# A change to a kernel

A Trainium2 kernel in raw Bass for eight cores. Each change is traced through the code before it is run; then its result is given, and at the end why.

## The inputs

From the reference program:

~~~python
D_MODEL = 1024
BATCH = 1
SEQ = 512
DEPTH = 1
N_META = 16
CHUNK = 64
PAD = CHUNK - N_META
M_HEADS = 4
R_HEADS = 4
HEAD_DIM = D_MODEL // (M_HEADS + R_HEADS)
M_WIDTH = M_HEADS * HEAD_DIM
R_WIDTH = R_HEADS * HEAD_DIM
MIX_WIDTH = M_WIDTH + R_WIDTH
PROJ_WIDTH = 4 * M_WIDTH + 4 * R_WIDTH + 2 * M_HEADS
PEER_HEADS = 8
PEER_KEYS = 128
PEER_EXPERTS = PEER_KEYS * PEER_KEYS
PEER_TOPK = 16
PEER_QDIM = 256
PEER_TOKEN_BLOCK = 256
ROPE_BASE = 10000.0
EPS = 1e-6
kernel_name = "hymba_mlstm_retnet_peer_block"
F32 = jnp.float32
_drawn_inputs = setup_inputs
def setup_inputs(seed: int = 0) -> dict:
    key = jax.random.key(seed)
    ks = jax.random.split(key, 16)
    nrm = jax.random.normal
    x = nrm(ks[0], (BATCH, SEQ, D_MODEL), F32)
    meta_tokens = nrm(ks[1], (N_META, D_MODEL), F32)
    norm1_w = 1.0 + 0.01 * nrm(ks[2], (DEPTH, D_MODEL), F32)
    w_in = nrm(ks[3], (DEPTH, D_MODEL, PROJ_WIDTH), F32) * D_MODEL ** -0.5
    i_bias = 0.1 * nrm(ks[4], (DEPTH, M_HEADS), F32)
    f_bias = jnp.linspace(3.0, 6.0, M_HEADS, dtype=F32)[None, :] + 0.01 * nrm(ks[5], (DEPTH, M_HEADS), F32)
    gate_bias = jnp.concatenate([i_bias, f_bias], axis=-1)
    m_norm_w = 1.0 + 0.01 * nrm(ks[6], (DEPTH, M_WIDTH), F32)
    r_norm_w = 1.0 + 0.01 * nrm(ks[7], (DEPTH, R_WIDTH), F32)
    w_out = nrm(ks[8], (DEPTH, MIX_WIDTH, D_MODEL), F32) * MIX_WIDTH ** -0.5
    norm2_w = 1.0 + 0.01 * nrm(ks[9], (DEPTH, D_MODEL), F32)
    peer_w_query = nrm(ks[10], (DEPTH, D_MODEL, PEER_HEADS * PEER_QDIM), F32) * D_MODEL ** -0.5
    peer_sub_keys = nrm(ks[11], (DEPTH, 2, PEER_KEYS, PEER_QDIM // 2), F32) * (PEER_QDIM // 2) ** -0.5
    peer_w_down = nrm(ks[12], (DEPTH, PEER_EXPERTS, D_MODEL), F32) * D_MODEL ** -0.5
    peer_w_up = nrm(ks[13], (DEPTH, PEER_EXPERTS, D_MODEL), F32) * PEER_HEADS ** -0.5
    final_norm_w = 1.0 + 0.01 * nrm(ks[14], (D_MODEL,), F32)
    return {"x": x, "meta_tokens": meta_tokens, "norm1_w": norm1_w, "w_in": w_in,
            "gate_bias": gate_bias, "m_norm_w": m_norm_w, "r_norm_w": r_norm_w, "w_out": w_out,
            "norm2_w": norm2_w, "peer_w_query": peer_w_query, "peer_sub_keys": peer_sub_keys,
            "peer_w_down": peer_w_down, "peer_w_up": peer_w_up, "final_norm_w": final_norm_w}
def setup_inputs(seed=0):
    import zlib
    import numpy as np
    out = dict(_drawn_inputs(seed))
    spreads = {}
    factors = {'m_norm_w': 23.843, 'r_norm_w': 41.726, 'norm2_w': 21.29, 'final_norm_w': 33.123}
    for name, (base, spread) in spreads.items():
        noise = np.random.default_rng([zlib.crc32(name.encode()), seed]).standard_normal(out[name].shape)
        drawn = base * np.exp(spread * noise) if base else spread * noise
        out[name] = __import__('jax').numpy.asarray(drawn.astype(out[name].dtype))
    for name, factor in factors.items():
        out[name] = (out[name] * factor).astype(out[name].dtype)
    return out
~~~

## The kernel

This version passes the check below. Parts that the changes do not touch are left out, as marked.

~~~python
import math
from contextlib import ExitStack
import concourse.bass as bass
from concourse import mybir
F32 = mybir.dt.float32
F32R = mybir.dt.float32r
F16 = mybir.dt.float16
BF16 = mybir.dt.bfloat16
U32 = mybir.dt.uint32
ALU = mybir.AluOpType
ACT = mybir.ActivationFunctionType
AX = mybir.AxisListType
CORES = 8
P = 128
D = 1024
KD = D // P
SEQ = 512
META = 16
PAD = 16
TOK = PAD + META + SEQ
NQ = SEQ // CORES
MH, RH = 4, 4
NH = MH + RH
HQ = MH * NQ
PH = 8
PAIRS = PH // 2
TOPK = 16
TOP8 = 8
NKEY = 128
EPS = 1e-6
# ... lines 31 to 33 left out
KT = len(ROWS)
# ... lines 35 to 41 left out
S_AT = [(7, 0), (4, 0), (4, HQ), (5, 0), (5, HQ)]
S_ORDER = [1, 2, 3, 4, 0]
KHALF = TOK // 2
NORM_OF = [KT - 1] + list(range(KT - 1))
F_ROW = 32
G_ROWS = 2 * F_ROW
G_FIRST = TOK // 2
RING = 6
# ... lines 50 to 56 stand in the diff
C_IOTA = C_MASK + 2 * NQ
# ... lines 58 to 72 stand in the diff
    with ctx:
        def sb(name, shape, dt=F32, scope=ctx):
            return scope.enter_context(nc.sbuf_tensor(name, shape, dt))
        def sem(name):
            return ctx.enter_context(nc.semaphore(name))
        def share_place(name, *groups):
            made, most = [], 0
            for group in groups:
                with ExitStack() as region:
                    made += [sb(n, shape, dt, region) for n, shape, dt in group]
                most = max(most, sum(math.prod(shape[1:]) * (2 if dt in (F16, BF16) else 4) for n, shape, dt in group))
            sb(name, [P, -(-most // 4)])
            return made
        raw = sb("raw", [P, RING, D])
        ident = sb("ident", [P, P])
        consts = sb("consts", [P, C_END])
        keys_t = sb("keys_t", [P, 2, NKEY])
        head_gain = sb("head_gain", [P, NH])
        sums = sb("sums", [P, 16])
# ... lines 92 to 100 stand in the diff
            with ExitStack() as region:
                xf = sb("xf", [P, KT, D], scope=region)
# ... lines 103 to 106 left out
            with ExitStack() as region:
                with ExitStack() as inner:
                    natural = sb("natural", [P, 2, MH, P], scope=inner)
# ... lines 110 to 116 left out
                pm_h = sb("pm_h", [P, KT, HQ], F32R, region)
                pm_l = sb("pm_l", [P, KT, HQ], F32R, region)
# ... lines 119 to 139 stand in the diff
        tv = sb("tv", [P, TOPK])
        ti = sb("ti", [P, TOPK], U32)
# ... lines 142 to 145 left out
        expd = sb("expd", [P, PAIRS, TOPK])
        den = sb("den", [P, PAIRS, 2])
# ... lines 148 to 159 stand in the diff
        qrot = sb("qrot", [P, HQ])
        tmp = sb("tmp", [P, 2, HQ])
# ... lines 162 to 164 left out
        hx = sb("hx", [P, 2, HQ])
        hsq = sb("hsq", [P, 2, HQ])
        ps = ctx.enter_context(nc.psum_tensor("ps", [P, 8, 512], F32))
        x_loaded = [sem(f"x_loaded{t}") for t in range(KT)]
        w_loaded = [sem(f"w_loaded{u}") for u in range(RING)]
# ... lines 170 to 177 stand in the diff
        wg_hi, wg_lo, g_mm, g_an, g_ln, g_u, g_fl, bc_done = (sem(n) for n in ("wg_hi", "wg_lo", "g_mm", "g_an", "g_ln", "g_u", "g_fl", "bc_done"))
        ones_ready, d_pre, d_exp, d_mask, floor_ready = (sem(n) for n in ("ones_ready", "d_pre", "d_exp", "d_mask", "floor_ready"))
        q_ready, qp_done, qp_hi, qp_lo, rot_ready = (sem(n) for n in ("q_ready", "qp_done", "qp_hi", "qp_lo", "rot_ready"))
        s_done, p_ready, p_hi, p_lo, sr_done, pr_ready, pr_hi, pr_lo = (sem(n) for n in ("s_done", "p_ready", "p_hi", "p_lo", "sr_done", "pr_ready", "pr_hi", "pr_lo"))
# ... lines 182 to 195 stand in the diff
        def norm_banks(n):
            b = 2 * (n % 2)
            return ps[:, b:b + 2, :].rearrange("p b (k c) -> p (b k) c", c=P)
        def own_twice(b):
            ks = slice(b * KD // 2, (b + 1) * KD // 2)
            return xq[:, ks, :, :], norm_banks(0)[:, ks, OWN0:OWN0 + NQ].unsqueeze(2).broadcast_to([P, KD // 2, 2, NQ])
        def tile_cols(t):
            return slice(T0[t], T0[t] + ROWS[t])
# ... lines 204 to 219 stand in the diff
            return ap[:, 2 * b:2 * b + 2, :].rearrange("p k n -> p (k n)")
        @block.sync
        def _(sp):
            def load_block(b):
                n = ring_use(b)
                if n >= RING:
# ... lines 226 to 232 stand in the diff
                sp.dma_start(raw[:, n % RING, :], w_blocks[b, :, :]).then_inc(w_loaded[n % RING], 16)
            def load_tokens(t):
                sp.dma_start(xf[0:ROWS[t], t, :], x_keys[tile_cols(t), :]).then_inc(x_loaded[t], 16)
# ... lines 236 to 261 left out
            sp.dma_start(fgain[:, :], final_gain).then_inc(res_loaded, 16)
            for b in range(B_OM + RING, B_VR + 2):
                load_block(b)
            sp.wait_ge(den_done, 1)
# ... lines 266 to 278 stand in the diff
        @block.gpsimd
        def _(pool):
# ... lines 281 to 298 left out
            nc.gpsimd.tensor_copy(xo[:, :, 1, :], xt_l[:, :, OWN].bitcast(F32)).then_inc(xo_ready, 1)
            pool.wait_ge(d_exp, 2)
            last = prob[:, KT - 1, :]
            nc.gpsimd.affine_select(out=per_head(last), in_=per_head(last), compare_op=ALU.is_ge, fill=0.0, base=OWN0,
# ... lines 303 to 315 stand in the diff
                    pool.wait_ge(routed, 2 * i + k // TOP8 + 1)
                if n >= GRING:
                    pool.wait_ge(added, n - GRING + 1)
# ... lines 319 to 322 left out
        def _(act):
            own = [0]
            def link(ins):
                own[0] += 1
                ins.then_inc(act_step, 1)
                act.wait_ge(act_step, own[0])
# ... lines 329 to 342 left out
            def once(ap):
                return ap.rearrange("p (h q) -> p h q", q=2 * NQ)[:, :, 0:NQ]
# ... lines 345 to 406 left out
            def high_weights(*js):
                for j in js:
                    b = B_OM + j
# ... lines 410 to 427 stand in the diff
                high_weights(j + 1)
                copy_rows(g, 1)
# ... lines 430 to 457 left out
            rows_and_weights(2, 12)
            act.wait_ge(folded, 3)
# ... lines 460 to 520 stand in the diff
            def expert_diagonal(i, k):
# ... lines 522 to 526 left out
                if n >= DRING:
# ... lines 528 to 537 stand in the diff
                    if 1 <= i < PAIRS - 1 and k == 2:
# ... lines 539 to 545 stand in the diff
            act.wait_ge(f_dve, 1)
            nc.scalar.dma_start(out[:, 512:D], hg[NQ:P, 0:512]).then_inc(stored, 16)
        @block.vector
        def _(dve):
            own = [0]
# ... lines 551 to 555 left out
            def link(ins):
                step(ins)
                behind()
# ... lines 559 to 646 left out
            def weigh_scores(weights, ready):
                for t in S_ORDER:
                    bank, at = S_AT[t]
                    r = ROWS[t]
                    ins = nc.vector.scalar_tensor_tensor(prob[0:r, t, :], ps[0:r, bank, at:at + HQ], SCALE, weights[0:r, t, :], ALU.mult, ALU.mult)
# ... lines 652 to 658 left out
            def low_pa(g, b):
                dve.wait_ge(pa_hi, 4 * g + b + 1)
                low, bank = bank_tiles(b, 1)
                high, _ = bank_tiles(b, 0)
                nc.vector.tensor_tensor(low, bank, high.bitcast(F32), ALU.subtract).then_inc(pa_lo, 1)
            def low_weights(j):
                dve.wait_ge(w_hi, j + 1)
                nc.vector.tensor_tensor(split_place(j)[:, 1, :], raw[:, (B_OM + j) % RING, :], split_place(j)[:, 0, :].bitcast(F32),
# ... lines 667 to 673 stand in the diff
                dve.wait_ge(mean_done, g + 1)
                nc.vector.tensor_tensor(hx[:, g, :], hx[:, g, :], ps[:, 4 + g, 0:HQ], ALU.subtract).then_inc(xc_ready, 1)
                dve.wait_ge(xc_ready, g + 1)
                scale = gains(0) if g == 0 else per_head(og[:, 1, :])
                step(nc.vector.tensor_tensor(per_head(tmp[:, g, :]), per_head(hx[:, g, :]), scale, ALU.mult))
# ... lines 679 to 691 stand in the diff
            weigh_scores(prob, p_ready)
# ... lines 693 to 731 left out
            dve.wait_ge(o_ready, 2)
# ... lines 733 to 760 stand in the diff
                par = i % 2
                first, second = slice(0, TOP8), slice(TOP8, TOPK)
# ... lines 763 to 801 left out
            def dot(i, k):
                n = gather_at(i, k)
                dve.wait_ge(gathered[n % GRING], 16 * (n // GRING + 1))
                nc.vector.scalar_tensor_tensor(rows[:, n % GRING, 0, :], rows[:, n % GRING, 0, :], 1.0, hg[:, :], ALU.mult, ALU.mult,
                                               accum_out=dots[:, i, k:k + 1]).then_inc(dotted, 1)
            def gate_mask(i):
# ... lines 808 to 810 left out
                if i >= 2:
                    dve.wait_ge(diag_ready, (i - 1) * TOPK)
# ... lines 813 to 828 stand in the diff
                    if i < PAIRS - 1 and k == (2 if i == 0 else 5):
# ... lines 830 to 835 left out
        def _(pe):
            def three(out_ap, stat, mov, first=True, last=True):
                for i, (s_, m_) in enumerate(((stat[0], mov[0]), (stat[0], mov[1]), (stat[1], mov[0]))):
                    ins = nc.tensor.matmul(out_ap, s_, m_, start=first and i == 0, stop=last and i == 2)
# ... lines 840 to 845 stand in the diff
                pe.wait_ge(w_loaded[n % RING], 16 * (n // RING + 1))
                return raw[:, n % RING, :]
# ... lines 848 to 984 left out
            def mean(g):
                pe.wait_ge(x_ready, g + 1)
                nc.tensor.matmul(ps[:, 4 + g, 0:HQ], consts[:, C_MEAN:C_MEAN + P], hx[:, g, :], start=True, stop=True).then_inc(mean_done, 1)
            def variance(g):
                pe.wait_ge(sq_ready, g + 1)
                nc.tensor.matmul(ps[:, 4 + g, HQ:2 * HQ], consts[:, C_MEAN:C_MEAN + P], hsq[:, g, :], start=True, stop=True).then_inc(var_done, 1)
# ... lines 991 to 1015 left out
                fold(1, 4, 0)
# ... lines 1017 to 1119 stand in the diff
            nc.tensor.matmul(ps[:, 7, 0:1], consts[:, C_MASK:C_MASK + 2 * NQ], sums[:, KT + 2:KT + 3], start=True, stop=True).then_inc(y_summed, 1)
def shape_constants(np):
    f32 = np.float32
    consts = np.zeros((P, C_END), f32)
    half = P // 2
# ... lines 1125 to 1129 left out
    ret = np.zeros((P, KT, RH, NQ), f32)
# ... lines 1131 to 1135 left out
    gate_consts, rope = [], []
# ... lines 1137 to 1148 left out
        rope.append(np.stack([np.cos(ang), sin], axis=1).astype(f32))
    return consts, ret.reshape(P, KT, HQ), gate_consts, rope
def kernel(x, meta_tokens, norm1_w, w_in, gate_bias, m_norm_w, r_norm_w, w_out, norm2_w,
# ... lines 1152 to 1155 left out
    def columns(w):
        w = np.asarray(w)
        n = w.shape[1] // P
        return w.reshape(KD, P, n, P).transpose(2, 1, 0, 3).reshape(n, P, D)
    def gate_rows(g):
        rows = np.zeros(g.shape[:-1] + (G_ROWS,), g.dtype)
        rows[..., :MH] = g[..., :MH]
        rows[..., F_ROW:F_ROW + MH] = g[..., MH:]
        return rows
    w_in0 = np.asarray(w_in)[0]
# ... lines 1166 to 1173 stand in the diff
        "w_gates": gate_rows(w_in0[:, 4 * (MH + RH) * P:]).reshape(KD, P, G_ROWS).transpose(1, 0, 2),
# ... lines 1175 to 1181 stand in the diff
        "consts": consts,
        "ret": ret,
# ... lines 1184 to 1188 left out
    for c in range(CORES):
        front = np.zeros((PAD + NQ * (CORES - 1 - c), D), x0.dtype)
# ... lines 1191 to 1197 stand in the diff
    out = nc.dram_tensor("out_dram", (NQ, D), F32, kind="ExternalOutput").ap()
    mixer_peer_kernel(nc, *(args["in_" + n] for n in (
# ... lines 1200 to 1203 left out
~~~

## The check

Each version is built for the chip and then run in the instruction-level simulator with its race detector on. The run must end, and the outputs must be finite and agree with the reference within bounds. A version can fail by a data race, a semaphore race, a deadlock, NaN or inf, wrong values, a read of memory that it has not written, or a refusal by the build. The simulator fills memory that was never written with NaN and refuses most reads of bytes that still belong to an earlier tile. The race detector takes semaphore waits and drains, with what follows from them, as order. Queue order serves between TensorE's matmuls and transposes, except in the row-tile case below; on another engine it does not order a compute instruction's write after an earlier compute instruction's read, whatever the distance. It also counts as data races, when nothing orders them, two engines on one PSUM bank and 32-partition quadrant, reads included; two matmuls from different row tiles of one tiling mode into one bank and quadrant; and two Pool instructions in which different Q7 cores both read or both write the same 16 partitions, the cores being counted from each operand's start partition. A wait on an engine's compute instruction covers its earlier compute instructions. Most reads of SBUF or PSUM bytes last written under another tensor's name are refused, padding included.

## Change 1, to the kernel above

~~~diff
--- before.py
+++ after.py
@@ -50,7 +50,6 @@
 B_QM, B_QR, B_KM, B_KR, B_OM, B_VM, B_OR, B_VR, B_WO = range(0, 36, 4)
 B_PQ = B_WO + NH
 B_END = B_PQ + 4 * PAIRS
-MIXED = 4
 SPLITS = 4
 C_MEAN, C_ONE = 0, P
 C_MASK = 2 * P
@@ -58,15 +57,16 @@
 C_END = C_IOTA + TOPK
 GRING = 9
 DRING = 4
+LATE = range(B_PQ - 2, B_PQ)
 FIRST = range(B_PQ, B_PQ + 4)
 FINAL = range(FIRST.stop + RING, B_END)
-FIRST_SLOT = 10
+FIRST_SLOT = 14
 def gather_at(i, k):
     return i * TOPK + k
 def blocks_used(b):
-    return b + 1 if b < B_KR else b + 1 - (FIRST.stop - B_KR)
+    return b + 1 if b < B_KR else b + 1 - (B_WO - B_KR)
 def ring_use(b):
-    return b if b < B_PQ else None if b in FIRST or b in FINAL else b - len(FIRST)
+    return b if b < LATE.start else None if b in LATE or b in FIRST or b in FINAL else b - len(LATE) - len(FIRST)
 def mixer_peer_kernel(nc, x_keys, x_own_in, w_blocks, w_gates, gate_bias, head_gains, gain1_in, gain2_in, final_gain,
                       keys_in, ident_in, consts_in, gate_consts, rope_in, ret_in, w_experts, out):
     ctx = ExitStack()
@@ -92,9 +92,9 @@
         rstd = sb("rstd", [P, 8])
         xt_h, xt_l, w_split, pq_final = share_place("xt_place", [("xt_h", [P, KD, TOK], F32R), ("xt_l", [P, KD, TOK], F32R)],
                                                     [("w_split", [P, SPLITS, 2, D], F32R)], [("pq_final", [P, len(FINAL), D], F32)])
-        wk_h, wk_l, gain2, h_res, hg, fgain = share_place(
+        wk_h, wk_l, gain2, h_res, h_gained, fgain, hg = share_place(
             "wk_place", [("wk_h", [P, 2, D], F32R), ("wk_l", [P, 2, D], F32R)],
-            [("gain2", [P, D], F32), ("h_res", [P, D], F32), ("hg", [P, D], F32), ("fgain", [P, D // 2], F32)])
+            [(n, [P, D // 2], F32) for n in ("gain2", "h_res", "h_gained", "fgain")] + [("hg", [P, D], F32)])
         with ExitStack() as mixer_rows:
             xn_h = sb("xn_h", [P, KT, D], F32R, mixer_rows)
             xn_l = sb("xn_l", [P, KT, D], F32R, mixer_rows)
@@ -119,21 +119,18 @@
         with ExitStack() as region:
             rows = sb("rows", [P, GRING, 2, D], scope=region)
         with ExitStack() as region:
-            wo_split = sb("wo_split", [P, MH, 2, D], F32R, region)
+            wo_late = sb("wo_late", [P, len(LATE), D], scope=region)
         with ExitStack() as region:
-            sb("before_split", [P, FIRST_SLOT, D], scope=region)
-            pq_split = sb("pq_split", [P, 2, len(FIRST), D], F32R, region)
-        with ExitStack() as region:
-            sb("before_first", [P, FIRST_SLOT + len(FIRST), D], scope=region)
+            sb("before_first", [P, FIRST_SLOT, D], scope=region)
             pq_first = sb("pq_first", [P, len(FIRST), D], scope=region)
         sb("row_place", [P, 2 * KT * D + max(4 * TOK + 5 * KT * HQ, (KT + 2) * D + 3 * KD * G_ROWS)])
-        (qp_h, qp_l, paT, gmask, diag, junk2, qx, sc, sc_rest, cand, cand_rest, eq, pick, query_rows) = share_place(
+        (qp_h, qp_l, paT, gmask, diag, junk2, query_rows, qx, sc, sc_rest, cand, cand_rest, eq, pick) = share_place(
             "qp_place", [("qp_h", [P, KD, HQ], F32R), ("qp_l", [P, KD, HQ], F32R)],
             [("paT", [P, KD, MH, 2, NQ], F32R)],
-            [("gmask", [P, 2, TOPK, NQ], F32), ("diag", [P, DRING, NQ], F32), ("junk2", [P, D], BF16), ("qx", [P, 2, 2 * P], F32), ("sc", [P, 2, 2, NKEY], F32),
+            [("gmask", [P, 2, TOPK, NQ], F32), ("diag", [P, DRING, NQ], F32), ("junk2", [P, D // 2], BF16),
+             ("query_rows", [P, 2, 2 * P], F32), ("qx", [P, 2, 2 * P], F32), ("sc", [P, 2, 2, NKEY], F32),
              ("sc_rest", [P, 2, NKEY], F32), ("cand", [P, TOPK, TOPK], F32), ("cand_rest", [P, TOPK * TOPK], F32),
-             ("eq", [P, 2, 2 * TOP8, TOPK], F16), ("pick", [P, 2, 2 * TOP8, TOPK], F16)],
-            [("query_rows", [P, 2, 2, P], F32)])
+             ("eq", [P, 2, 2 * TOP8, TOPK], F16), ("pick", [P, 2, 2 * TOP8, TOPK], F16)])
         topv = sb("topv", [P, 2, TOPK])
         topi = sb("topi", [P, 2, TOPK], U32)
         topf = sb("topf", [P, 2, TOPK], F16)
@@ -148,12 +145,12 @@
         dots = sb("dots", [P, PAIRS, TOPK])
         acts = sb("acts", [P, PAIRS, TOPK])
         gates = sb("gates", [P, PAIRS, TOPK])
-        ret, y_l = share_place("ret_place", [("ret", [P, KT, HQ], F32)], [("y_l", [P, NH, 2, NQ], F32R)])
-        rope, xt2 = share_place("rope_place", [("rope", [P, 2, TOK], F32)], [("xt2", [P, KD, P], F32)])
-        xq, xo, xp = share_place("xq_place", [("xq", [P, KD, 2, NQ], F32)], [("xo", [P, KD, 2, NQ], F32R)], [("xp", [P, KD, 2, NQ], F32R)])
+        ret = sb("ret", [P, KT, HQ])
+        rope, xt2 = share_place("rope_place", [("rope", [P, 2, TOK], F32)], [("xt2", [P, KD // 2, 2, NQ], F32)])
+        xq, xo = share_place("xq_place", [("xq", [P, KD, 2, NQ], F32)], [("xo", [P, KD, 2, NQ], F32R)])
         ones_r = sb("ones_r", [P, P], F32R)
         gb = sb("gb", [G_ROWS, 1])
-        gconst, y_h = share_place("gconst_place", [("gconst", [MH, TOK + MH * P], F32)], [("y_h", [P, NH, 2, NQ], F32R)])
+        gconst, y = share_place("gconst_place", [("gconst", [MH, TOK + MH * P], F32)], [("y", [P, NH, NQ], F32)])
         own_rows = sb("own_rows", [MH, 2, NQ])
         u_col = sb("u_col", [P, KT, MH])
         qT = sb("qT", [P, 2, HQ])
@@ -170,8 +167,8 @@
         gathered = [sem(f"gathered{s}") for s in range(GRING)]
         first_loaded, wg_loaded, const_loaded, table_loaded = (sem(n) for n in ("first_loaded", "wg_loaded", "const_loaded", "table_loaded"))
         res_loaded, stored = sem("res_loaded"), sem("stored")
-        pq_loaded, xo_ready, w_hi, w_lo_pool, w_lo_dve, w_spent, nat_hi, nat_ready, folded, yh_ready = (
-            sem(n) for n in ("pq_loaded", "xo_ready", "w_hi", "w_lo_pool", "w_lo_dve", "w_spent", "nat_hi", "nat_ready", "folded", "yh_ready"))
+        pq_loaded, late_loaded, xo_ready, w_hi, w_lo_pool, w_lo_dve, w_spent, nat_hi, nat_ready, folded = (
+            sem(n) for n in ("pq_loaded", "late_loaded", "xo_ready", "w_hi", "w_lo_pool", "w_lo_dve", "w_spent", "nat_hi", "nat_ready", "folded"))
         w_used, k_hi, k_lo, k_done, k_turned = (sem(n) for n in ("w_used", "k_hi", "k_lo", "k_done", "k_turned"))
         act_step, dve_step = sem("act_step"), sem("dve_step")
         nt_r, nt_xn, nt_tr, nt_hi, nt_lo, own_xn, own_tr, xq_act, xq_dve, xn_hi, xn_split = (sem(n) for n in ("nt_r", "nt_xn", "nt_tr", "nt_hi", "nt_lo", "own_xn", "own_tr", "xq_act", "xq_dve", "xn_hi", "xn_split"))
@@ -182,14 +179,14 @@
         den_done, den_read, pa_done, pa_hi, pa_lo = (sem(n) for n in ("den_done", "den_read", "pa_done", "pa_hi", "pa_lo"))
         o_ready, x_ready, mean_done, xc_ready, sq_ready, var_done, hr_ready, y_ready = (
             sem(n) for n in ("o_ready", "x_ready", "mean_done", "xc_ready", "sq_ready", "var_done", "hr_ready", "y_ready"))
-        op_done, hg_ready, h_ready, n2_tr, xt2_ready = (sem(n) for n in ("op_done", "hg_ready", "h_ready", "n2_tr", "xt2_ready"))
+        hg_ready, h_ready, n2_tr, xt2_first, xt2_second = (sem(n) for n in ("hg_ready", "h_ready", "n2_tr", "xt2_first", "xt2_second"))
         final_loaded, y_done = sem("final_loaded"), sem("y_done")
-        pq_hi, pq_lo_pool, pq_lo_dve, xp_hi, xp_ready, q_turned = (sem(n) for n in ("pq_hi", "pq_lo_pool", "pq_lo_dve", "xp_hi", "xp_ready", "q_turned"))
+        query_read, q_turned, doubled, hg_doubled = (sem(n) for n in ("query_read", "q_turned", "doubled", "hg_doubled"))
         sc_cut, top_known, qx_ready, sc_done, sc_ready, sc_used = (sem(n) for n in ("sc_cut", "top_known", "qx_ready", "sc_done", "sc_ready", "sc_used"))
         dist_ready, exp_ready, routed, dotted, gated, diag_ready, added = (
             sem(n) for n in ("dist_ready", "exp_ready", "routed", "dotted", "gated", "diag_ready", "added"))
-        h_squared, y_squared, y_summed, f_r, f_dve = (
-            sem(n) for n in ("h_squared", "y_squared", "y_summed", "f_r", "f_dve"))
+        h_squared, h_summed, y_squared, y_summed, f_r, f_dve = (
+            sem(n) for n in ("h_squared", "h_summed", "y_squared", "y_summed", "f_r", "f_dve"))
         block = ctx.enter_context(nc.Block())
         def per_head(ap):
             return ap.rearrange("p (h q) -> p h q", q=NQ)
@@ -204,16 +201,18 @@
         def bank_tiles(b, part):
             return paT[:, 2 * b:2 * b + 2, :, part, :], ps[:, b, :].rearrange("p (k h q) -> p k h q", k=2, q=NQ)
         def split_place(j):
-            first = B_WO - B_OM
-            return wo_split[:, j - first, :, :] if first <= j < first + MH else w_split[:, j % SPLITS, :, :]
-        def row_parts(g, pair, part):
-            return ps[:, (4 if g == MIXED else 6) + pair, :].rearrange("p (h a c) -> p h a c", h=2, a=2)[:, :, part, :]
+            return w_split[:, j % SPLITS, :, :]
+        def row_parts(pair, part):
+            return ps[:, 6 + pair, :].rearrange("p (h a c) -> p h a c", h=2, a=2)[:, :, part, :]
         def row_place(g, pair):
-            return query_rows[:, pair, :, :] if g == MIXED else natural[:, g % 2, 2 * pair:2 * pair + 2, :]
-        def low_first(n):
-            return pq_split[:, 1, n, :], pq_first[:, n, :], pq_split[:, 0, n, :].bitcast(F32)
-        def transposed(half):
-            return ps[:, 2 + half, :].rearrange("p (k c q) -> p k c q", c=2, q=NQ)
+            return natural[:, g % 2, 2 * pair:2 * pair + 2, :]
+        def token_half(n):
+            return xt2[:, 2 * n:2 * n + 2, :, :].rearrange("p j a q -> p (j a q)"), ps[:, 1 + 2 * n, 0:2 * P]
+        def turned_query(i, half):
+            at = (2 + i % 2) * P
+            return ps[:, 2 + half, at:at + P]
+        def column_tile(bank, half):
+            return ps[half * NQ:(half + 1) * NQ, bank, :]
         def lo_ready(j):
             return (w_lo_dve if j % 2 else w_lo_pool), j // 2 + 1
         def two_tiles(ap, b):
@@ -226,7 +225,7 @@
                     before = n - RING
                     if B_KR <= before < B_OM:
                         sp.wait_ge(k_lo, before - B_KR + 1)
-                    elif before >= B_OM:
+                    elif B_OM <= before < B_WO:
                         sp.wait_ge(*lo_ready(before - B_OM))
                     else:
                         sp.wait_ge(w_used, blocks_used(before))
@@ -266,13 +265,16 @@
             sp.wait_ge(pr_lo, 2)
             for n, b in enumerate(FIRST):
                 sp.dma_start(pq_first[:, n, :], w_blocks[b, :, :]).then_inc(pq_loaded, 16)
-            for b in range(B_VR + 2, B_PQ):
+            for b in range(B_VR + 2, LATE.start):
                 load_block(b)
+            sp.wait_ge(pa_done, 2 * (KD // 2))
+            for n, b in enumerate(LATE):
+                sp.dma_start(wo_late[:, n, :], w_blocks[b, :, :]).then_inc(late_loaded, 16)
+            sp.wait_ge(w_spent, B_WO - B_OM)
+            for n, b in enumerate(FINAL):
+                sp.dma_start(pq_final[:, n, :], w_blocks[b, :, :]).then_inc(final_loaded, 16)
             for b in range(FIRST.stop, FINAL.start):
                 load_block(b)
-            sp.wait_ge(op_done, 2)
-            for n, b in enumerate(FINAL):
-                sp.dma_start(pq_final[:, n, :], w_blocks[b, :, :]).then_inc(final_loaded, 16)
             sp.wait_ge(f_dve, 1)
             sp.dma_start(out[:, 0:512], hg[0:NQ, 0:512]).then_inc(stored, 16)
             sp.wait_ge(stored, 32)
@@ -303,13 +305,10 @@
                                     pattern=[[0, MH], [1, NQ]], channel_multiplier=-1).then_inc(d_mask, 1)
             split_low(2)
             split_low(3)
-            for j in range(0, B_PQ - B_OM, 2):
+            for j in range(0, B_WO - B_OM, 2):
                 pool.wait_ge(w_hi, j + 1)
                 nc.gpsimd.tensor_tensor(split_place(j)[:, 1, :], raw[:, (B_OM + j) % RING, :], split_place(j)[:, 0, :].bitcast(F32),
                                         ALU.subtract).then_inc(w_lo_pool, 1)
-            for n in range(len(FIRST) // 2, len(FIRST)):
-                pool.wait_ge(pq_hi, n + 1)
-                nc.gpsimd.tensor_tensor(*low_first(n), ALU.subtract).then_inc(pq_lo_pool, 1)
             for n in range(PAIRS * TOPK):
                 i, k = divmod(n, TOPK)
                 if k % TOP8 == 0:
@@ -410,18 +409,14 @@
                     act.wait_ge(w_loaded[b % RING], 16 * (b // RING + 1))
                     if j < SPLITS:
                         act.wait_ge(k_done, RH)
-                    elif b < B_WO:
+                    else:
                         act.wait_ge(w_spent, j - SPLITS + 1)
-                    elif b < B_WO + MH:
-                        act.wait_ge(pa_done, 2 * (KD // 2))
-                    else:
-                        act.wait_ge(w_spent, j - MH - SPLITS + 1)
                     nc.scalar.copy(split_place(j)[:, 0, :], raw[:, b % RING, :]).then_inc(w_hi, 1)
             def copy_rows(g, pair):
                 act.wait_ge(w_spent, MH * g + 2 * pair + 2)
-                if 2 <= g < MIXED:
+                if g >= 2:
                     act.wait_ge(folded, g - 1)
-                nc.scalar.copy(row_place(g, pair), row_parts(g, pair, 0)).then_inc(nat_hi, 1)
+                nc.scalar.copy(row_place(g, pair), row_parts(pair, 0)).then_inc(nat_hi, 1)
             def rows_and_weights(g, j):
                 high_weights(j)
                 copy_rows(g, 0)
@@ -460,61 +455,34 @@
             nc.scalar.activation(og[:, 1, :], ps[:, 5, HQ:2 * HQ], ACT.Exp, scale=-1.0)
             nc.scalar.copy(tmp[:, 1, :], ps[:, 5, HQ:2 * HQ]).then_inc(o_ready, 1)
             high_pa(1, 3)
-            high_weights(16, 17)
             copy_rows(3, 0)
-            high_weights(18)
             copy_rows(3, 1)
-            high_weights(19, 20)
             head_square(1)
-            high_weights(21)
             head_rstd(1)
-            high_weights(22, 23)
-            for n in range(len(FIRST)):
-                act.wait_ge(pq_loaded, 16 * len(FIRST))
-                act.wait_ge(x_ready, 2)
-                nc.scalar.copy(pq_split[:, 0, n, :], pq_first[:, n, :]).then_inc(pq_hi, 1)
-            def row_rstd(n, part, src, ready, squared):
-                at = KT + 2 * n
+            def read_query(i):
+                act.wait_ge(w_used, blocks_used(B_PQ + 4 * i + 3))
+                nc.scalar.copy(query_rows[:, i % 2, :], ps[:, 4 + i % 2, 0:2 * P]).then_inc(query_read, 1)
                 for half in range(2):
-                    act.wait_ge(*ready(half))
-                    nc.scalar.activation(junk2[part, half * 512:(half + 1) * 512], src(half), ACT.Square,
-                                         accum_out=sums[part, at + half:at + half + 1]).then_inc(squared, 1)
-                    act.wait_ge(squared, half + 1)
-                    if half == 0:
-                        link(nc.scalar.activation(sums[part, at:at + 1], sums[part, at:at + 1], ACT.Identity, bias=EPS, scale=1.0 / D))
-                link(nc.scalar.activation(sums[part, at:at + 1], sums[part, at + 1:at + 2], ACT.Ln, bias=sums[part, at:at + 1], scale=1.0 / D))
-                return nc.scalar.activation(rstd[part, KT + n:KT + n + 1], sums[part, at:at + 1], ACT.Exp, scale=-0.5)
+                    act.wait_ge(q_turned, 2 * i + half + 1)
+                    nc.scalar.copy(qx[:, i % 2, half * P:(half + 1) * P], turned_query(i, half)).then_inc(qx_ready, 1)
+                for half in range(2):
+                    act.wait_ge(sc_done, 2 * i + half + 1)
+                    if i >= 2:
+                        act.wait_ge(sc_used, 2 * (i - 2) + half + 1)
+                    nc.scalar.copy(sc[:, i % 2, half, :], ps[:, 2 + half, (i % 2) * NKEY:(i % 2 + 1) * NKEY]).then_inc(sc_ready, 1)
+            act.wait_ge(n2_tr, 1)
+            nc.scalar.copy(*token_half(0)).then_inc(xt2_first, 1)
+            act.wait_ge(hg_ready, 2)
+            nc.scalar.copy(h_res[:, :], ps[:, 0, :]).then_inc(h_ready, 1)
+            nc.scalar.activation(junk2[:, :], ps[:, 0, :], ACT.Square, accum_out=sums[:, KT:KT + 1]).then_inc(h_squared, 1)
+            read_query(0)
+            act.wait_ge(h_summed, 1)
+            link(nc.scalar.activation(sums[:, KT + 1:KT + 2], ps[:, 7, 1:2], ACT.Ln, bias=EPS, scale=1.0 / D))
+            link(nc.scalar.activation(rstd[:, KT:KT + 1], sums[:, KT + 1:KT + 2], ACT.Exp, scale=-0.5))
+            norm2 = rstd[:, KT:KT + 1]
             for half in range(2):
-                act.wait_ge(n2_tr, half + 1)
-                nc.scalar.copy(xp[:, 4 * half:4 * half + 4, 0, :], transposed(half)[:, :, 0, :]).then_inc(xp_hi, 1)
-            for half in range(2):
-                act.wait_ge(xp_ready, half + 1)
-                nc.scalar.copy(xt2[:, 4 * half:4 * half + 4, :].rearrange("p k n -> p (k n)"), ps[:, 2 + half, :]).then_inc(xt2_ready, 1)
-            def read_scores(i, half):
-                par = i % 2
-                act.wait_ge(sc_done, 2 * i + half + 1)
-                if i >= 2:
-                    act.wait_ge(sc_used, 2 * (i - 2) + half + 1)
-                nc.scalar.copy(sc[:, par, half, :], ps[:, 2 + half, par * NKEY:(par + 1) * NKEY]).then_inc(sc_ready, 1)
-            for half in range(2):
-                copy_rows(MIXED, half)
-            for half in range(2):
-                act.wait_ge(q_turned, half + 1)
-                nc.scalar.copy(qx[:, 0, half * P:(half + 1) * P], ps[:, 2 + half, 2 * P:3 * P]).then_inc(qx_ready, 1)
-                read_scores(0, half)
-            for half in range(2):
-                act.wait_ge(hg_ready, half + 1)
-                nc.scalar.copy(h_res[:, half * 512:(half + 1) * 512], ps[:, half, :]).then_inc(h_ready, 1)
-            link(row_rstd(0, slice(0, P), lambda half: h_res[:, half * 512:(half + 1) * 512], lambda half: (h_ready, half + 1), h_squared))
-            norm2 = rstd[:, KT:KT + 1]
-            def query(i):
-                par = i % 2
-                for half in range(2):
-                    act.wait_ge(w_used, blocks_used(B_PQ + 4 * i + 2 * half + 1))
-                    if i >= 2:
-                        act.wait_ge(sc_done, 2 * (i - 2) + half + 1)
-                    nc.scalar.copy(per_head(qx[:, par, half * P:(half + 1) * P]), once(ps[:, 4 + half, par * 2 * P:(par + 1) * 2 * P])).then_inc(qx_ready, 1)
-                    read_scores(i, half)
+                act.wait_ge(doubled, half + 1)
+                nc.scalar.copy(hg[:, half * 512:(half + 1) * 512], ps[:, 1 - half, :]).then_inc(hg_doubled, 1)
             def exp_gates(i):
                 act.wait_ge(dist_ready, i + 1)
                 nc.scalar.activation(expd[:, i, :], dist[:, i, :], ACT.Exp, scale=norm2, accum_out=den[:, i, 0:1]).then_inc(exp_ready, 1)
@@ -528,10 +496,10 @@
                     act.wait_ge(added, n - DRING + 1)
                 nc.scalar.mul(diag[:, n % DRING, :], gmask[:, i % 2, k, :], acts[:, i, k:k + 1]).then_inc(diag_ready, 1)
             exp_gates(0)
-            query(1)
-            query(2)
+            read_query(1)
+            read_query(2)
             exp_gates(1)
-            query(3)
+            read_query(3)
             for i in range(PAIRS):
                 for k in range(TOPK):
                     expert_diagonal(i, k)
@@ -539,7 +507,7 @@
                         exp_gates(i + 1)
             nc.scalar.preload_act_table_set("natural_log_exp_and_others")
             act.wait_ge(y_done, 1)
-            nc.scalar.activation(junk2[:, 0:512], ps[:, 6, :], ACT.Square, accum_out=sums[:, KT + 2:KT + 3]).then_inc(y_squared, 1)
+            nc.scalar.activation(junk2[:, :], ps[:, 6, :], ACT.Square, accum_out=sums[:, KT + 2:KT + 3]).then_inc(y_squared, 1)
             act.wait_ge(y_summed, 1)
             link(nc.scalar.activation(sums[:, KT + 3:KT + 4], ps[:, 7, 0:1], ACT.Ln, bias=EPS, scale=1.0 / D))
             nc.scalar.activation(rstd[:, KT + 1:KT + 2], sums[:, KT + 3:KT + 4], ACT.Exp, scale=-0.5).then_inc(f_r, 1)
@@ -667,7 +635,7 @@
                                         ALU.subtract).then_inc(w_lo_dve, 1)
             def weight_parts(g, pair):
                 dve.wait_ge(nat_hi, 2 * g + pair + 1)
-                nc.vector.tensor_tensor(row_place(g, pair), row_place(g, pair), row_parts(g, pair, 1), ALU.add).then_inc(nat_ready, 1)
+                nc.vector.tensor_tensor(row_place(g, pair), row_place(g, pair), row_parts(pair, 1), ALU.add).then_inc(nat_ready, 1)
             def gains(g):
                 return head_gain[:, g * MH:(g + 1) * MH].unsqueeze(2).broadcast_to([P, MH, NQ])
             def center(g):
@@ -679,13 +647,7 @@
             def head_outputs(g):
                 dve.wait_ge(hr_ready, g + 1)
                 behind()
-                twice, heads = [P, MH, 2, NQ], slice(g * MH, (g + 1) * MH)
-                nc.vector.tensor_tensor(y_h[:, heads, :, :], per_head(tmp[:, g, :]).unsqueeze(2).broadcast_to(twice),
-                                        per_head(hsq[:, g, :]).unsqueeze(2).broadcast_to(twice), ALU.mult).then_inc(yh_ready, 1)
-                dve.wait_ge(yh_ready, g + 1)
-                link(nc.vector.tensor_tensor(hx[:, g, :], tmp[:, g, :], hsq[:, g, :], ALU.mult))
-                nc.vector.tensor_tensor(y_l[:, heads, :, :], per_head(hx[:, g, :]).unsqueeze(2).broadcast_to(twice),
-                                        y_h[:, heads, :, :].bitcast(F32), ALU.subtract).then_inc(y_ready, 1)
+                nc.vector.tensor_tensor(y[:, g * MH:(g + 1) * MH, :], per_head(tmp[:, g, :]), per_head(hsq[:, g, :]), ALU.mult).then_inc(y_ready, 1)
             dve.wait_ge(s_done, KT)
             dve.wait_ge(d_exp, 2)
             dve.wait_ge(d_mask, 1)
@@ -733,28 +695,23 @@
             link(nc.vector.tensor_scalar(og[:, 1, :], og[:, 1, :], 1.0, None, ALU.add))
             step(nc.vector.reciprocal(og[:, 1, :], og[:, 1, :]))
             weight_parts(3, 0)
-            low_weights(17)
             weight_parts(3, 1)
             behind()
             link(nc.vector.tensor_tensor(og[:, 1, :], og[:, 1, :], tmp[:, 1, :], ALU.mult))
             step(nc.vector.tensor_tensor(per_head(og[:, 1, :]), per_head(og[:, 1, :]), gains(1), ALU.mult))
-            low_weights(19)
             dve.wait_ge(folded, 4)
             nc.vector.tensor_copy(hx[:, 1, :], ps[:, 5, 0:HQ]).then_inc(x_ready, 1)
             dve.wait_ge(x_ready, 2)
             behind()
             center(1)
-            low_weights(21)
             head_outputs(1)
-            low_weights(23)
-            for n in range(len(FIRST) // 2):
-                dve.wait_ge(pq_hi, n + 1)
-                nc.vector.tensor_tensor(*low_first(n), ALU.subtract).then_inc(pq_lo_dve, 1)
             dve.wait_ge(res_loaded, 48)
+            dve.wait_ge(w_used, blocks_used(B_PQ - 1))
             for half in range(2):
-                cols = slice(half * 512, (half + 1) * 512)
-                dve.wait_ge(op_done, half + 1)
-                nc.vector.tensor_tensor(hg[:, cols], ps[:, half, :], gain2[:, cols], ALU.mult).then_inc(hg_ready, 1)
+                cols = slice(half * 2 * P, (half + 1) * 2 * P)
+                nc.vector.tensor_tensor(h_gained[:, cols], ps[:, 0, cols], gain2[:, cols], ALU.mult).then_inc(hg_ready, 1)
+            dve.wait_ge(n2_tr, 2)
+            nc.vector.tensor_copy(*token_half(1)).then_inc(xt2_second, 1)
             iota = consts[:, C_IOTA:C_IOTA + TOPK]
             square = [P, TOPK, TOPK]
             def route(i):
@@ -813,16 +770,10 @@
                 full = [P, TOPK, NQ]
                 nc.vector.tensor_tensor(gmask[:, i % 2, :, :], consts[:, C_MASK:C_MASK + NQ].unsqueeze(1).broadcast_to(full),
                                         gates[:, i, :].unsqueeze(2).broadcast_to(full), ALU.mult).then_inc(gated, 1)
-            for half in range(2):
-                dve.wait_ge(xp_hi, half + 1)
-                ks = slice(4 * half, 4 * half + 4)
-                nc.vector.tensor_tensor(xp[:, ks, 1, :], transposed(half)[:, :, 1, :], xp[:, ks, 0, :].bitcast(F32), ALU.subtract).then_inc(xp_ready, 1)
-            for half in range(2):
-                weight_parts(MIXED, half)
-            dve.wait_ge(hg_ready, 2)
             route(0)
             route(1)
             gate_mask(0)
+            dve.wait_ge(hg_doubled, 2)
             for i in range(PAIRS):
                 for k in range(TOPK):
                     dot(i, k)
@@ -840,6 +791,12 @@
                 return ins
             def block_of(b):
                 n = ring_use(b)
+                if b in LATE:
+                    pe.wait_ge(late_loaded, 16 * len(LATE))
+                    return wo_late[:, b - LATE.start, :]
+                if b in FIRST:
+                    pe.wait_ge(pq_loaded, 16 * len(FIRST))
+                    return pq_first[:, b - FIRST.start, :]
                 if b in FINAL:
                     pe.wait_ge(final_loaded, 16 * len(FINAL))
                     return pq_final[:, b - FINAL.start, :]
@@ -1017,103 +974,76 @@
             pe.wait_ge(pr_lo, 2)
             weighted_tokens(pr_h, pr_l, after={0: mlstm_fold, 1: lambda: mean(0), 4: lambda: variance(0), 5: retention_gates, 6: retention_fold})
             pe.wait_ge(res_loaded, 48)
-            pe.wait_ge(pa_lo, 6)
-            def residual(half):
-                nc.tensor.matmul(ps[:, half, :], ident[:, :], h_res[:, half * 512:(half + 1) * 512], start=True, stop=False)
+            pe.wait_ge(pa_lo, 5)
+            def residual(bank):
+                for half in range(2):
+                    nc.tensor.matmul(column_tile(bank, half), ident[:, half * NQ:(half + 1) * NQ], h_res[:, :], start=True, stop=False)
             residual(0)
             pe.wait_ge(nat_ready, 6)
             head_values(3)
-            residual(1)
             pe.wait_ge(o_ready, 2)
             fold(3, 5, 0)
-            def out_rows(h, y, part, half, last=False):
-                return nc.tensor.matmul(ps[:, half, :], y[:, h, :, :].rearrange("p c q -> p (c q)"),
-                                        split_place(B_WO - B_OM + h)[:, part, half * 512:(half + 1) * 512], start=False, stop=last)
+            def out_rows(h):
+                w = block_of(B_WO + h)
+                for half in range(2):
+                    ins = nc.tensor.matmul(column_tile(0, half), y[:, h, :], w[:, half * 512:(half + 1) * 512], start=False, stop=h == NH - 1)
+                ins.then_inc(w_used, 1)
+                return ins
             pe.wait_ge(y_ready, 1)
-            for h in range(MH):
-                pe.wait_ge(*lo_ready(B_WO - B_OM + h))
-                for y, part in ((y_h, 0), (y_h, 1), (y_l, 0)):
-                    for half in range(2):
-                        out_rows(h, y, part, half)
-                if h == 0:
-                    mean(1)
-                if h == 1:
-                    variance(1)
-            pe.wait_ge(yh_ready, 2)
-            for half in range(2):
-                for h in range(MH, NH):
-                    pe.wait_ge(w_hi, B_WO - B_OM + h + 1)
-                    out_rows(h, y_h, 0, half)
+            out_rows(0)
+            mean(1)
+            out_rows(1)
+            out_rows(2)
+            variance(1)
+            out_rows(3)
             pe.wait_ge(y_ready, 2)
-            for half in range(2):
-                for h in range(MH, NH):
-                    out_rows(h, y_l, 0, half)
-            for half in range(2):
-                for h in range(MH, NH):
-                    pe.wait_ge(*lo_ready(B_WO - B_OM + h))
-                    ins = out_rows(h, y_h, 1, half, h == NH - 1)
-                ins.then_inc(op_done, 1)
+            for h in range(MH, NH):
+                out_rows(h)
             for half in range(2):
                 pe.wait_ge(hg_ready, half + 1)
-                for k in range(4 * half, 4 * half + 4):
-                    ins = nc.tensor.transpose(ps[:, 2 + half, (k % 4) * P:(k % 4 + 1) * P], hg[:, k * P:(k + 1) * P], ident[:, :])
+                for j in range(2):
+                    ins = nc.tensor.transpose(ps[:, 1 + 2 * half, j * P:(j + 1) * P], h_gained[:, (2 * half + j) * P:(2 * half + j + 1) * P], ident[:, :])
                 ins.then_inc(n2_tr, 1)
-            def expert_query(i, half, second):
-                w = block_of(B_PQ + 4 * i + 2 * half + second)
-                at = (i % 2) * 2 * P + second * P
-                for k in range(KD):
-                    ins = nc.tensor.matmul(ps[:, 4 + half, at:at + P], w[:, k * P:(k + 1) * P], xt2[:, k, :], start=k == 0, stop=k == KD - 1)
-                ins.then_inc(w_used, 1)
-            def key_scores(i, half):
-                pe.wait_ge(qx_ready, 2 * i + half + 1)
-                if i >= 1:
-                    pe.wait_ge(sc_ready, 2 * i + half - 1)
-                at = (i % 2) * NKEY
-                nc.tensor.matmul(ps[:, 2 + half, at:at + NKEY], qx[:, i % 2, half * P:(half + 1) * P], keys_t[:, half, :],
-                                 start=True, stop=True).then_inc(sc_done, 1)
-            def first_query(n, half):
-                pe.wait_ge(*((pq_lo_dve, n + 1) if n < len(FIRST) // 2 else (pq_lo_pool, n + 1 - len(FIRST) // 2)))
-                pe.wait_ge(xp_ready, half + 1)
-                for k in range(half * KD // 2, (half + 1) * KD // 2):
-                    ins = nc.tensor.matmul(ps[:, 4 + n // 2, (n % 2) * 2 * P:(n % 2 + 1) * 2 * P].rearrange("p (a c) -> p a c", a=2),
-                                           xp[:, k, :, :].rearrange("p a q -> p (a q)"), pq_split[:, :, n, k * P:(k + 1) * P],
-                                           start=k == 0, stop=k == KD - 1)
-                if half == 1:
-                    ins.then_inc(w_spent, 1)
-            def turn_queries(half):
-                pe.wait_ge(nat_ready, 2 * MIXED + half + 1)
-                pe.wait_ge(xt2_ready, half + 1)
-                for second in range(2):
-                    at = 2 * P + second * NQ
-                    ins = nc.tensor.matmul(ps[:, 2 + half, at:at + NQ], query_rows[:, half, second, :], consts[:, C_MASK:C_MASK + NQ],
-                                           start=True, stop=True)
-                ins.then_inc(q_turned, 1)
-            for n, half in ((0, 0), (2, 0), (0, 1), (1, 0), (1, 1), (2, 1), (3, 0), (3, 1)):
-                first_query(n, half)
+            def expert_query(i):
+                for part in range(2):
+                    if i == 0:
+                        pe.wait_ge(xt2_second if part else xt2_first, 1)
+                    w = [block_of(B_PQ + 4 * i + 2 * part + second) for second in range(2)]
+                    for k in range(KD // 2):
+                        for second in range(2):
+                            ins = nc.tensor.matmul(column_tile(4 + i % 2, second)[:, 0:2 * P], xt2[:, 2 * part + k // 2, k % 2, :],
+                                                   w[second][:, 2 * k * P:2 * (k + 1) * P], start=part == k == 0, stop=part == 1 and k == KD // 2 - 1)
+                    ins.then_inc(w_used, 2)
+            def turn_queries(i):
+                pe.wait_ge(query_read, i + 1)
+                for half in range(2):
+                    nc.tensor.transpose(turned_query(i, half), query_rows[:, i % 2, half * P:(half + 1) * P], ident[:, :]).then_inc(q_turned, 1)
+            def key_scores(i):
+                for half in range(2):
+                    pe.wait_ge(qx_ready, 2 * i + half + 1)
+                    nc.tensor.matmul(ps[:, 2 + half, (i % 2) * NKEY:(i % 2 + 1) * NKEY], qx[:, i % 2, half * P:(half + 1) * P], keys_t[:, half, :],
+                                     start=True, stop=True).then_inc(sc_done, 1)
+            expert_query(0)
             turn_queries(0)
-            key_scores(0, 0)
-            turn_queries(1)
-            key_scores(0, 1)
-            pe.wait_ge(xt2_ready, 2)
-            pe.wait_ge(nat_ready, 2 * MIXED + 2)
+            key_scores(0)
+            pe.wait_ge(h_squared, 1)
+            nc.tensor.matmul(ps[:, 7, 1:2], consts[:, C_MASK:C_MASK + 2 * NQ], sums[:, KT:KT + 1], start=True, stop=True).then_inc(h_summed, 1)
+            for half in range(2):
+                part = slice(half * NQ, (half + 1) * NQ)
+                nc.tensor.matmul(ps[:, 1 - half, :], consts[part, C_MASK:C_MASK + 2 * NQ], h_gained[part, :], start=True, stop=True).then_inc(doubled, 1)
             for i in range(1, PAIRS):
-                pe.wait_ge(qx_ready, 2 * i - 1)
-                expert_query(i, 0, 0)
-                expert_query(i, 0, 1)
-                expert_query(i, 1, 0)
-                key_scores(i, 0)
-                expert_query(i, 1, 1)
-                key_scores(i, 1)
-            pe.wait_ge(h_ready, 2)
-            def column_tile(half):
-                return ps[half * NQ:(half + 1) * NQ, 6, :]
-            for half in range(2):
-                nc.tensor.matmul(column_tile(half), ident[:, 0:NQ], h_res[:, half * 512:(half + 1) * 512], start=True, stop=False)
+                if i >= 2:
+                    pe.wait_ge(sc_ready, 2 * (i - 1))
+                expert_query(i)
+                turn_queries(i)
+                key_scores(i)
+            pe.wait_ge(h_ready, 1)
+            residual(6)
             for n in range(PAIRS * TOPK):
                 last = n == PAIRS * TOPK - 1
                 pe.wait_ge(diag_ready, n + 1)
                 for half in range(2):
-                    ins = nc.tensor.matmul(column_tile(half), diag[:, n % DRING, :], rows[:, n % GRING, 1, half * 512:(half + 1) * 512],
+                    ins = nc.tensor.matmul(column_tile(6, half), diag[:, n % DRING, :], rows[:, n % GRING, 1, half * 512:(half + 1) * 512],
                                            start=False, stop=last)
                 ins.then_inc(y_done if last else added, 1)
             pe.wait_ge(y_squared, 1)
@@ -1166,8 +1096,8 @@
     part = [w_in0[:, n * MH * P:(n + 1) * MH * P] for n in range(8)]
     mq, mk, mv, mo, rq, rk, rv, rg = (columns(w) for w in part)
     mk_turned = np.asarray(part[1]).T.reshape(MH, P, D)
-    pq = columns(np.asarray(peer_w_query)[0])
-    pq = np.stack([pq[2 * (i + second * PAIRS) + s] for i in range(PAIRS) for s in range(2) for second in range(2)])
+    pq = np.asarray(peer_w_query)[0].reshape(2, 2, 2, P, 2, PAIRS, 2 * P)
+    pq = pq.transpose(5, 1, 4, 3, 2, 0, 6).reshape(4 * PAIRS, P, D)
     consts, ret, gate_consts, rope = shape_constants(np)
     shared = {
         "w_blocks": np.concatenate([mq, rq, mk_turned, rk, mo, mv, rg, rv, np.asarray(w_out)[0].reshape(NH, P, D), pq], axis=0),
@@ -1175,7 +1105,7 @@
         "gate_bias": gate_rows(np.asarray(gate_bias)).reshape(G_ROWS, 1),
         "head_gains": np.concatenate([np.asarray(m_norm_w).reshape(MH, P), np.asarray(r_norm_w).reshape(RH, P)], axis=0).T,
         "gain1": np.broadcast_to(np.asarray(norm1_w).reshape(1, D), (P, D)),
-        "gain2": np.broadcast_to(np.asarray(norm2_w).reshape(1, D), (P, D)),
+        "gain2": np.repeat(np.asarray(norm2_w).reshape(2, D // 2), NQ, axis=0),
         "final_gain": np.repeat(np.asarray(final_norm_w).reshape(2, D // 2), NQ, axis=0),
         "keys": np.asarray(peer_sub_keys)[0].transpose(2, 0, 1),
         "ident": np.eye(P, dtype=np.float32),
@@ -1191,7 +1121,7 @@
         own = x0[NQ * c:NQ * (c + 1)]
         in_maps.append({**shared,
                         "in_x_keys": np.ascontiguousarray(np.concatenate([front, meta, x0[:NQ * (c + 1)]], axis=0)),
-                        "in_x_own": np.ascontiguousarray(np.concatenate([own, own], axis=0)),
+                        "in_x_own": np.concatenate([own[:, :D // 2], own[:, D // 2:]], axis=0),
                         "in_gate_consts": gate_consts[c], "in_rope": rope[c]})
     nc = bacc.Bacc("TRN2", target_bir_lowering=False, num_devices=1)
     args = {n: nc.dram_tensor(n, a.shape, F32, kind="ExternalInput").ap() for n, a in in_maps[0].items()}
~~~

### Trace

1. The diff, hunk by hunk.
- Constants: `MIXED` goes; `LATE` = blocks 38, 39; `FIRST` = 40..43; `FINAL` = 50..55; `FIRST_SLOT` 14; `blocks_used` and `ring_use` change.
- Places: wk_place gets half-width `gain2`, `h_res`, `h_gained`, `fgain` and full `hg`. `wo_late` sits at the start of the row place and `pq_first` at block 14. `query_rows` joins the third group of qp_place. `xt2` is [P,4,2,64], and one `y` replaces `y_h`/`y_l`.
- Semaphores: eight go and seven come.
- SP: loads for LATE and FINAL. Pool: w_out and first-query splits go.
- ACT: splits go; `read_query`, Square from bank 0 and `hg` from banks 1 and 0 come.
- DVE: one `y` product, `h_gained`, half of `xt2`.
- PE: fp32 output projection in column tiles of bank 0, transposes to banks 1 and 3, queries in banks 4/5, turned queries in banks 2/3, a sum in bank 7, doubling in banks 1/0.
- Host: layouts of the query weights, `gain2` and `x_own`.

2. Ring numbers. B_KR=12, B_OM=16, B_WO=32, B_PQ=40. `ring_use` gives 32..37 for blocks 32..37 and 38..43 for 44..49. Loading n=32 has before=26 and waits for `lo_ready(10)`; n=37 waits for `lo_ready(15)`. Loading n=38 has before=32 and waits for `w_used` 32+1-20=13; n=43 waits for 18. The PE has given 12 before w_out, then one per `out_rows`: 13..20. Each overwrite follows its reader, and the PE wait for n=38 is `w_loaded[2]` >= 112, the seventh load of that slot. Counts agree.

3. Does SP block itself? It waits `pa_done` 8 before LATE and `w_spent` 16 before FINAL. `copy_rows(3, 1)` also waits for `w_spent` 4*3+2+2=16, so that value is reached by value projection 3. `head_values(3)` precedes `out_rows`, so neither wait needs LATE or FINAL data. The split copies now end at j=15, and Pool's range(0,16,2) ends at 14. No cycle.

4. Row place. `wo_late` is at 0..2D, over `xn_h`, whose weighted-token reads end with `pa_done` 8. `natural` lies after the two xn tensors, at 10D, and is untouched. `pq_first` was at 10+4=14 and still is, loaded after `pr_lo` 2. The row place is 10240+8704=18944 floats = 18.5D, so 18D fits. Gathers wait on `routed`, which follows `key_scores(0)`, itself after all `out_rows` and `expert_query(0)`. So `rows` overwrites both only after their last reads.

5. `pq_final` (6D) overlays `w_split` (8D). `w_spent` 16 is the last PE use of the splits, and the low-part writers precede those uses. Closed.

6. Space. The third qp group was 5120 floats. It loses 256 with `junk2` halved and gains 512 for `query_rows`: 5376, up 1 KiB. The ret, rope, xq and gconst places keep their maxima. The full total needs left-out allocations and cannot be formed.

7. wk_place: 4*512+1024 floats = 3D within 4D. `fgain` now overlays `wk_h`, where `gain2` and `h_res` already lay; the waits ahead of those DMAs are left out. `x_own` is [128,512] and `gain2` repeats each half 64 times, matching the tiles.

8. Output projection. `residual(0)` takes `ident[:, half*64:(half+1)*64]` against `h_res`, giving rows half*64+m. Each start=True covers two quadrants, 0-63 or 64-127, so neither clears the other. Bank 0's old contents were last read for g=1, b=0, and `pa_lo` 5 = 4*1+0+1 covers it. Bank 1 no longer needs 6 here, since its next writer waits on `hg_ready`, behind every `low_pa` on DVE, each of which waited on `pa_hi`. `out_rows` ends with stop at h=7.

9. `y` over `gconst`: written at the point of the old `y_h`. `behind()` and `hr_ready` stand before the read of `tmp` and `hsq`; shapes are [P,4,64] on all sides. `mean(1)` needs `x_ready` 2, which needs `folded` 4, whose fold is issued before `out_rows(0)`. No cycle.

10. Bank 0 readers. DVE waits `w_used` >= 20, the count after `out_rows(7)`. ACT reads bank 1 after `n2_tr` 1 while DVE may still read bank 0; ACT reads bank 0 only after `hg_ready` 2. PE writes bank 3 for the second half, and DVE reads it after `n2_tr` 2. No bank is met by two engines. Overwriting `h_res` by ACT follows the PE residual read through that chain.

11. Feature order. `xt2[:, jj, a, q]` holds feature a*512+jj*128+p. `expert_query` uses jj=2*part+k//2, a=k%2. The host splits rows as (a, part, kj, P) and puts column chunk 2*kj+a, with block 4i+2*part+second and head second*4+i. For k=3, part=1: jj=3, a=1, feature 896+p, chunk 3, kj=1, a=1: 512+256+128+p. Equal.

12. `expert_query` flags: `start=part == k == 0` holds only at part 0, k 0, for both column tiles. Each part gives `then_inc(w_used, 2)`. Is 2 legal on a matmul? The Trainium skill overview says compute semaphores increment by 1; it does not say a larger add is refused, so some doubt remains. By value: 20+4=24 = `blocks_used(43)`, then 28, 32, 36 for i=3. ACT waits for just these, all from PE in order.

13. Banks 2/3. The turned query is at columns 256.. or 384.., scores at 0.. or 128... ACT reads bank 2 after `q_turned` 1 while PE transposes into bank 3; `key_scores` half 0 writes bank 2 after `qx_ready` 1, half 1 writes bank 3 after `qx_ready` 2. The next turn waits for `query_read`, which ACT gives after its previous score copies. DVE's read of bank 3 precedes `xt2_second`, waited for before part 1 of query 0. Middle trip i=2: bank 4 was read before `query_read` 1, and `qx` slot 0 was read by PE before `q_turned` 5. Closed.

14. Norm. Square of bank 0 adds into `sums[:, 5]`; PE sums both halves with the mask into column 1 of bank 7, after `h_squared`. Bank 7's readers were behind `nat_ready` and `y_ready`. ACT issues the Square before `read_query(0)`, PE serves query 0 before waiting, so no cycle.

15. Doubling. K=64 row tiles at 0 and 64 write banks 1 and 0, so the two row tiles never share a bank. Bank 1's ACT read ended at `xt2_first`, bank 0's at `h_squared`. Row p receives `h_gained[half*64 + p%64]`, copied from bank 1-half to its half of `hg`. DVE waits `hg_doubled` 2 before the dots.

16. Router chain. ACT does `exp_gates(0)`, queries 1 and 2; query 2 needs `sc_used` 2 from `route(0)`, whose inputs came from `read_query(0)`. Query 3 needs `route(1)`, fed by query 1. PE for i=2 waits `sc_ready` 2. `residual(6)` reads the new `h_res` after `h_ready` 1, in the layout of the expert tiles. The chain runs through.

17. Weighing. No printed line gives a fault. The riskiest new access is the row-tiled write of bank 0 in the doubling, closed by `pe.wait_ge(h_squared, 1)`. Remaining doubts are the increment of 2, the 1 KiB of growth and left-out lines. The forecast is a pass.

Verdict before the run: it passes the check (chance of passing: 83 in 100).

### Result

The version passed the check. It also gave the right result on a Trainium2 chip.

## Why change 1 passed

A near version failed with a semaphore race:

~~~text
SemaphoreRace: PE (I-2684) waits for semaphore $196 xt2_ready >= 1, which can be met by Activation (I-681) (incremented it to 1) and also by DVE (I-1296) (incremented it to 2): on hardware the wait may pass after either.
~~~

From that version to this one:

~~~diff
--- before.py
+++ after.py
@@ -180,5 +180,5 @@
         o_ready, x_ready, mean_done, xc_ready, sq_ready, var_done, hr_ready, y_ready = (
             sem(n) for n in ("o_ready", "x_ready", "mean_done", "xc_ready", "sq_ready", "var_done", "hr_ready", "y_ready"))
-        hg_ready, h_ready, n2_tr, xt2_ready = (sem(n) for n in ("hg_ready", "h_ready", "n2_tr", "xt2_ready"))
+        hg_ready, h_ready, n2_tr, xt2_first, xt2_second = (sem(n) for n in ("hg_ready", "h_ready", "n2_tr", "xt2_first", "xt2_second"))
         final_loaded, y_done = sem("final_loaded"), sem("y_done")
         query_read, q_turned, doubled, hg_doubled = (sem(n) for n in ("query_read", "q_turned", "doubled", "hg_doubled"))
@@ -472,5 +472,5 @@
                     nc.scalar.copy(sc[:, i % 2, half, :], ps[:, 2 + half, (i % 2) * NKEY:(i % 2 + 1) * NKEY]).then_inc(sc_ready, 1)
             act.wait_ge(n2_tr, 1)
-            nc.scalar.copy(*token_half(0)).then_inc(xt2_ready, 1)
+            nc.scalar.copy(*token_half(0)).then_inc(xt2_first, 1)
             act.wait_ge(hg_ready, 2)
             nc.scalar.copy(h_res[:, :], ps[:, 0, :]).then_inc(h_ready, 1)
@@ -712,5 +712,5 @@
                 nc.vector.tensor_tensor(h_gained[:, cols], ps[:, 0, cols], gain2[:, cols], ALU.mult).then_inc(hg_ready, 1)
             dve.wait_ge(n2_tr, 2)
-            nc.vector.tensor_copy(*token_half(1)).then_inc(xt2_ready, 1)
+            nc.vector.tensor_copy(*token_half(1)).then_inc(xt2_second, 1)
             iota = consts[:, C_IOTA:C_IOTA + TOPK]
             square = [P, TOPK, TOPK]
@@ -1008,5 +1008,5 @@
                 for part in range(2):
                     if i == 0:
-                        pe.wait_ge(xt2_ready, part + 1)
+                        pe.wait_ge(xt2_second if part else xt2_first, 1)
                     w = [block_of(B_PQ + 4 * i + 2 * part + second) for second in range(2)]
                     for k in range(KD // 2):
~~~

The delicate place is `xt2`, now filled by two engines. ACT writes the first half from bank 1 with `nc.scalar.copy(*token_half(0)).then_inc(xt2_first, 1)`. DVE writes the second from bank 3 with `nc.vector.tensor_copy(*token_half(1)).then_inc(xt2_second, 1)`. ACT waits for `n2_tr` 1 and DVE for `n2_tr` 2, but nothing orders the two copies: DVE can finish first if ACT is late.

Part 0 of `expert_query(0)` reads only what ACT wrote, and part 1 adds what DVE wrote. `pe.wait_ge(xt2_second if part else xt2_first, 1)` gives each wait a single producer.

In the near version both copies incremented `xt2_ready`, and PE waited for `part + 1`. The message says that PE's wait for 1 "can be met by Activation (I-681)" and also by DVE (I-1296). A DVE increment arriving first would let part 0 read a half that ACT had not written. Every differing line belongs to that split. The deciding rule comes from the message: a wait that either of two unordered increments can meet is refused, because on hardware it may pass after either.

The trace in hindsight. The forecast was right. The decisive place was only grazed: step 13 used `xt2_second` for bank 3, and step 15 used `xt2_first` for bank 1. Step 12 noted that the `w_used` counts all come from PE, but no step asked the same of the waits for `xt2`, and step 17 ranked the write of bank 0 in the doubling as riskiest instead. The result settles the doubt of step 12: `then_inc(w_used, 2)` on a matmul builds, passes and gave the right result on the chip. It also settles step 6's 1 KiB of growth (5120 to 5376 floats), which fits. Step 7 left the waits ahead of the `gain2` and `h_res` loads open, and step 4 took the place of `natural` partly from left-out lines; the run found no fault there.

To carry over. When a change splits the filling of one buffer between two engines, check that each wait for a part counts only the engine that writes that part, unless the wait needs the full total, or the other engine's increments are ordered after the wait or after the increments that it counts.
